# A change to a kernel

A Trainium2 kernel in raw Bass. Each change is traced through the code before it is run; then its result is given, and at the end why.

## The inputs

From the reference program:

~~~python
D_MODEL = 1024
BATCH = 1
SEQ = 512
DEPTH = 1
HEAD_DIM = 64
LRU_WIDTH = D_MODEL // 2
LRU_BLOCKS = 8
LRU_BLOCK_DIM = LRU_WIDTH // LRU_BLOCKS
CONV_WIDTH = 4
LRU_C = 8.0
NSA_HEADS = D_MODEL // 128
NSA_KV_HEADS = 2
NSA_GROUP = NSA_HEADS // NSA_KV_HEADS
NSA_WIDTH = NSA_HEADS * HEAD_DIM
NSA_KV_WIDTH = NSA_KV_HEADS * HEAD_DIM
CMP_LEN = 32
CMP_STRIDE = 16
SLC_LEN = 64
N_SELECT = 16
WINDOW = 512
SLC_Q_CHUNK = 32
FOX_HEADS = D_MODEL // 128
FOX_WIDTH = FOX_HEADS * HEAD_DIM
Q_BLOCK = 128
D_MIX = LRU_WIDTH + NSA_WIDTH + FOX_WIDTH
IN_SPLITS = (LRU_WIDTH, LRU_WIDTH,
             NSA_WIDTH, NSA_KV_WIDTH, NSA_KV_WIDTH, NSA_KV_WIDTH, NSA_KV_WIDTH, NSA_KV_WIDTH, NSA_KV_WIDTH,
             3 * NSA_HEADS, NSA_WIDTH,
             FOX_WIDTH, FOX_WIDTH, FOX_WIDTH, FOX_HEADS, FOX_WIDTH)
D_IN = sum(IN_SPLITS)
IN_OFFSETS = tuple(int(o) for o in np.cumsum(IN_SPLITS)[:-1])
NORM_EPS = 1e-6
NEG_INF = -1e30
FORCE_SCORE = 1e9
def setup_inputs(seed: int = 0) -> dict:
    key = jax.random.key(seed)
    ks = jax.random.split(key, 22)
    f32 = jnp.float32
    def nrm(k, shape, scale):
        return jax.random.normal(k, shape, f32) * scale
    L = DEPTH
    a0 = jax.random.uniform(ks[10], (L, LRU_WIDTH), f32, 0.9, 0.999)
    return {
        'x': nrm(ks[0], (BATCH, SEQ, D_MODEL), 1.0),
        'norm_g': 1.0 + nrm(ks[1], (L, D_MODEL), 0.1),
        'w_in': nrm(ks[2], (L, D_MODEL, D_IN), D_MODEL ** -0.5),
        'w_out': nrm(ks[3], (L, D_MIX, D_MODEL), D_MIX ** -0.5),
        'conv_w': nrm(ks[4], (L, CONV_WIDTH, LRU_WIDTH), CONV_WIDTH ** -0.5),
        'conv_b': nrm(ks[5], (L, LRU_WIDTH), 0.02),
        'lru_wa': nrm(ks[6], (L, LRU_BLOCKS, LRU_BLOCK_DIM, LRU_BLOCK_DIM), LRU_BLOCK_DIM ** -0.5),
        'lru_ba': nrm(ks[7], (L, LRU_WIDTH), 0.1),
        'lru_wx': nrm(ks[8], (L, LRU_BLOCKS, LRU_BLOCK_DIM, LRU_BLOCK_DIM), LRU_BLOCK_DIM ** -0.5),
        'lru_bx': nrm(ks[9], (L, LRU_WIDTH), 0.1),
        'lru_lambda': jnp.log(a0) - jnp.log1p(-a0),
        'nsa_q_g': 1.0 + nrm(ks[11], (L, HEAD_DIM), 0.1),
        'nsa_k_g': 1.0 + nrm(ks[12], (L, 3, HEAD_DIM), 0.1),
        'cmp_pe_k': nrm(ks[13], (L, CMP_LEN, HEAD_DIM), 0.1),
        'cmp_pe_v': nrm(ks[14], (L, CMP_LEN, HEAD_DIM), 0.1),
        'cmp_wk': nrm(ks[15], (L, CMP_LEN, HEAD_DIM, HEAD_DIM), (CMP_LEN * HEAD_DIM) ** -0.5),
        'cmp_wv': nrm(ks[16], (L, CMP_LEN, HEAD_DIM, HEAD_DIM), (CMP_LEN * HEAD_DIM) ** -0.5),
        'nsa_gate_b': nrm(ks[17], (L, 3 * NSA_HEADS), 0.1),
        'fox_q_g': 1.0 + nrm(ks[18], (L, HEAD_DIM), 0.1),
        'fox_k_g': 1.0 + nrm(ks[19], (L, HEAD_DIM), 0.1),
        'fox_f_b': 2.0 + nrm(ks[20], (L, FOX_HEADS), 0.5),
    }
def setup_inputs(seed=0):
    import zlib
    import numpy as np
    out = dict(_drawn_inputs(seed))
    spreads = {}
    factors = {'conv_b': 3.551,
     'lru_ba': 8.0,
     'lru_bx': 8.0,
     'nsa_q_g': 8.0,
     'nsa_k_g': 8.0,
     'cmp_pe_k': 8.0,
     'cmp_pe_v': 3.499,
     'nsa_gate_b': 8.0,
     'fox_q_g': 5.491,
     'fox_k_g': 5.369}
    for name, (base, spread) in spreads.items():
        noise = np.random.default_rng([zlib.crc32(name.encode()), seed]).standard_normal(out[name].shape)
        drawn = base * np.exp(spread * noise) if base else spread * noise
        out[name] = jnp.asarray(drawn.astype(out[name].dtype))
    for name, factor in factors.items():
        out[name] = (out[name] * factor).astype(out[name].dtype)
    return out
~~~

## The kernel

This version passes the check below. Parts that the changes do not touch are left out, as marked.

~~~python
from contextlib import ExitStack
import numpy as np
import concourse.bass as bass
from concourse import mybir
F32 = mybir.dt.float32
F32R = mybir.dt.float32r
BF16 = mybir.dt.bfloat16
ACT = mybir.ActivationFunctionType
ALU = mybir.AluOpType
AX = mybir.AxisListType
P = 128
SEQ, D = 512, 1024
HD = 64
KT = D // P
NT = SEQ // P
LRU_T = 512 // P
HEADS = 8
KVH = 2
GROUP = HEADS // KVH
CMP_LEN, CMP_STRIDE = 32, 16
N_CMP = (SEQ - CMP_LEN) // CMP_STRIDE + 1
CMP_PAD = 32
CONV = 4
D_MIX = 1536
ET = D_MIX // P
EPS = 1e-6
NEG = -1e30
CHUNKS = ([("u", j) for j in range(4)] + [("kc", 0), ("vc", 0), ("ks", 0), ("kw", 0)]
          + [("nq", j) for j in range(4)] + [("vn", j) for j in range(3)] + [("zl", j) for j in range(4)]
          + [("fq", j) for j in range(4)] + [("fk", 0), ("vf", 0), ("vf", 1)] + [("fk", j) for j in range(1, 4)]
          + [("vf", 2), ("vf", 3)] + [("zn", j) for j in range(4)] + [("zf", j) for j in range(4)])
N_IN = len(CHUNKS)
N_STREAM = N_IN + ET
AT = {x: c for c, x in enumerate(CHUNKS)}
NORMED = [c for c, (kind, _) in enumerate(CHUNKS) if kind in ("ks", "kw", "nq", "fq", "fk")]
TOKEN_MAJOR = {"vn": 3, "vf": 2}
FG_W = HEADS + 3 * HEADS
VN_W = 2 * KVH * HD + FG_W
VN_P = VN_W // TOKEN_MAJOR["vn"]
NSA_END = AT["zl", 3] + 1
FOX_END = AT["zn", 3] + 1
RAW, HL = 3, 4
AHEAD = 3
T_LAG, V_LAG = 5, 7
VISITS = {0: (0,), 3: tuple(range(1, NT))}
TILES = (1, 2, 0, 0, 3, 1, 2, 3)
S_RING, P_RING, M_RING, R_RING = 4, 6, 8, 4
KEYS = 3 * P
PT_W = (NT - 1) * KEYS + NT * P
MIDDLE = 3
COLS = {"u": 0, "zl": 512, "nq": 1024, "kc": 1536, "vc": 1664, "ks": 1792, "vs": 1920, "kw": 2048, "vw": 2176,
        "gl": 2304, "zn": 2328, "fq": 2840, "fk": 3352, "vf": 3864, "fl": 4376, "zf": 4384}
CH = {}
_at = 0
for _n, _w in (("norm_g", KT), ("conv_w", CONV * LRU_T), ("conv_b", LRU_T), ("ba", LRU_T), ("bx", 2 * LRU_T),
               ("lam", LRU_T), ("nq_g", 1), ("kcmp_g", 1), ("ks_g", 1), ("kw_g", 1), ("fq_g", 1), ("fk_g", 1),
               ("fg_b", FG_W), ("pe_k", CMP_LEN // 2), ("pe_v", CMP_LEN // 2)):
    CH[_n] = _at
    _at += _w
CH_W = _at
IDENT, BLOCK, CAUSAL, CMPMASK, CONST_W = 0, P, 2 * P, 3 * P, 3 * P + NT * CMP_PAD
# ... lines 62 to 67 stand in the diff
X_PARTS = KT
QUARTER = P // NT
WARM_UP = 12
HALF = D // 2
GATES_AT = {("u", 2): 0, ("u", 3): 1, ("kc", 0): 3}
GAIN = {"ks": "ks_g", "kw": "kw_g", "nq": "nq_g", "fq": "fq_g", "fk": "fk_g"}
def program(nc, xT, x_tok, w_in, w_out, chan, const, lru_w, cmp_w, out):
    ctx = ExitStack()
    with ctx:
        def sem(name):
            return ctx.enter_context(nc.semaphore(name))
        def sb(name, shape, dt=F32, where=ctx):
            return where.enter_context(nc.sbuf_tensor(name, shape, dt))
        raw = sb("raw", [P, RAW, D])
        sb("wh_gap", [P, 16])
        wh = sb("wh", [P, HL, D], F32R)
        wl = sb("wl", [P, HL, D], F32R)
        cst = sb("cst", [P, CONST_W])
        chn = sb("chn", [P, CH_W])
        ident, block_mean = (cst[:, o:o + P] for o in (IDENT, BLOCK))
        mask_row = sb("mask_row", [P, SEQ])
        ones = mask_row[:, SEQ - P:]
        c_rows = sb("c_rows", [P, SEQ], F32R)
        log_f = c_rows[96:96 + HEADS, :].bitcast(F32)
        rstd_bc = sb("rstd_bc", [P, SEQ])
        rstd_col = sb("rstd_col", [P, NT])
        y_lru = sb("y_lru", [P, LRU_T, SEQ])
        gates = sb("gates", [P, NT, FG_W])
        qr = sb("qr", [P, 2, SEQ])
        sq = sb("sq", [P, SEQ])
        std = sb("std", [P, SEQ])
        work = sb("work", [P, SEQ])
        small = sb("small", [P, 8])
        eps1, eps64, one1, half_eps = small[:, 0:1], small[:, 1:2], small[:, 2:3], small[:, 3:5]
        csp = sb("csp", [P, 2, LRU_T])
        negmax = sb("negmax", [P, M_RING])
        rsum = sb("rsum", [P, R_RING, 2])
        rcp = sb("rcp", [P, R_RING, 2])
        k_cmp = sb("k_cmp", [HD, KVH, CMP_PAD])
        v_nsa = sb("v_nsa", [P, NT, VN_W])
        fg = v_nsa[:, :, VN_W - FG_W:]
        o_nsa = sb("o_nsa", [P, HEADS // 2, SEQ])
        k_cmp_parts = sb("k_cmp_parts", [P, KVH, 2, CMP_PAD], F32R)
        k_cmp_h, k_cmp_l = k_cmp_parts[:, :, 0, :], k_cmp_parts[:, :, 1, :]
        v_cmp = sb("v_cmp", [HD, KVH, CMP_PAD])
        v_blocks = sb("v_blocks", [P, KVH, GROUP * HD])
        cmp_stat = sb("cmp_stat", [P, 3, HEADS])
        with ExitStack() as v:
            xh = sb("xh", [P, KT, SEQ], F32R, v)
            xl = sb("xl", [P, KT, SEQ], F32R, v)
            with ExitStack() as m:
# ... lines 119 to 125 left out
                with ExitStack() as w:
                    u_pad, xc, tau, ig = ([None] * LRU_T for _ in range(4))
# ... lines 128 to 151 left out
            with ExitStack() as m:
                yh = sb("yh", [P, ET, SEQ], F32R, m)
                yl = sb("yl", [P, ET, SEQ], F32R, m)
        with ExitStack() as v:
            x_res = sb("x_res", [P, NT, D], F32, v)
            y_out = sb("y_out", [P, NT, D], F32, v)
        bank = [ctx.enter_context(nc.psum_tensor(f"bank{i}", [P, SEQ], F32)) for i in range(8)]
        PROJ = (bank[6], bank[0], bank[1])
        AUX_A, AUX_B, MEAN = bank[2], bank[3], bank[4]
        NORM_W = bank[5]
        SCORE = (bank[4], bank[5], bank[6], bank[0])
        PT = (bank[7], bank[1])
        PTB = len(PT)
        OUT = (bank[2], bank[3])
# ... lines 166 to 204 left out
        out_sum, out_ready, res_loaded, stored = sem("out_sum"), sem("out_ready"), sem("res_loaded"), sem("stored")
# ... lines 206 to 216 left out
        def proj_bank(unit):
            first = max(proj_units(c) for c in (0, NSA_END, FOX_END) if proj_units(c) <= unit)
            return PROJ[(unit - first) % len(PROJ)]
# ... lines 220 to 234 left out
        def half_of(s):
            return slice(s * HD, (s + 1) * HD)
        def const_rows(s):
            return slice((1 - s) * HD, (1 - s) * HD + 3)
        def query_and_ones(h):
            if h // 2 in Q_SLOT:
                return wl[:, Q_SLOT[h // 2] % HL, h % 2 * SEQ:(h % 2 + 1) * SEQ]
# ... lines 242 to 255 left out
        def wait_slot(eng, c):
            k = c - HL
# ... lines 258 to 268 left out
        def scores_of(u):
            group, h, b, _ = unit(u)
# ... lines 271 to 274 left out
        def low_query(u):
            group, h, _, _ = unit(u)
# ... lines 277 to 284 left out
        def out_of(w):
            group, i, _ = pairs[w]
# ... lines 287 to 323 left out
        def steps(first, last):
            return [(s, (lambda u: u if first <= u < last else None)) for s in range(first, last + V_LAG + PAIR_UNITS)]
        def values_step(first, last, s):
            w, r = divmod(s - V_LAG - PAIR_UNITS, PAIR_UNITS)
            return (w, VISITS[r]) if r in VISITS and first <= w * PAIR_UNITS < last else None
# ... lines 329 to 332 left out
        def _(sp):
            def load_w(c):
                if c >= N_STREAM:
                    return
                if c >= RAW:
                    sp.wait_ge(wl_ready, c - RAW + 1)
                src = (w_in[c] if c < N_IN else w_out[c - N_IN])[:, 0:width(c)]
                sp.dma_start(raw[:, c % RAW, 0:width(c)], src).then_inc(raw_loaded[c % RAW], 16)
            def stack(c):
                n = nth_normed(c)
                sp.wait_ge(h_ready, 2 * n + 2)
                sp.wait_ge(l_ready, n + 1)
                for s in range(2):
                    own, other = half_of(s), half_of(1 - s)
                    planes = key_planes(c, s)
                    for plane in planes[:1] if CHUNKS[c][0] == "fk" else planes:
                        sp.dma_start(plane[other, :].bitcast(F32), plane[own, :].bitcast(F32)).then_inc(stacked, 16)
            def place_queries(i):
                sp.wait_ge(h_ready, 2 * nth_normed(AT["fq", i]) + 2)
                if i == 0:
                    sp.wait_ge(cmp_prod, 2)
                elif i in Q_SLOT:
                    sp.wait_ge(fox_consts, 4)
                    sp.wait_ge(proj_done, proj_units(Q_SLOT[i] - HL + 1))
                else:
                    sp.wait_ge(s_ready, NSA_UNITS + PAIR_UNITS)
                for s in range(2):
                    own, other = half_of(s), half_of(1 - s)
                    dst = query_and_ones(2 * i + s)
                    sp.dma_start(dst[own, :].bitcast(F32), q_fox[own, 2 * i + s, :].bitcast(F32)).then_inc(q_placed[i], 16)
                    if i in Q_SLOT:
                        sp.dma_start(dst[other, :].bitcast(F32), q_first[other, s, :].bitcast(F32)).then_inc(q_placed[i], 16)
            def place_zeros():
                sp.wait_ge(cmp_prod, 2)
                sp.wait_ge(fox_consts, 4)
                for s in range(2):
                    other = half_of(1 - s)
                    sp.dma_start(kl_fox[other, s::2, :].bitcast(F32),
                                 q_first[other, s:s + 1, :].bitcast(F32).broadcast_to([HD, HEADS // 2, SEQ])
                                 ).then_inc(zeros_placed, 16)
            def place_c(i):
                sp.wait_ge(c_ready, 1)
                sp.wait_ge(zeros_placed, 32)
                for h in (2 * i, 2 * i + 1):
                    sp.dma_start(kl_fox[const_rows(h % 2), h, :].bitcast(F32),
                                 c_rows[h:h + 65:32, :].bitcast(F32)).then_inc(c_placed[i], 16)
            def pair_up(i):
                sp.wait_ge(proj_read, proj_units(AT["kc" if i == 0 else "vc", 0]) + 1)
                for g in range(KVH):
                    half = slice(g * HD, (g + 1) * HD)
                    sp.dma_start(kv_pair[0:HD, i, g, :], kv_cm[half, i, :]).then_inc(kv_shifted[i], 16)
                    sp.dma_start(kv_pair[HD:P, i, g, 0:SEQ - 1], kv_cm[half, i, 1:SEQ]).then_inc(kv_shifted[i], 16)
            for i in range(X_PARTS):
                part = slice(i * KT // X_PARTS, (i + 1) * KT // X_PARTS)
                sp.dma_start(x_raw[:, part, :], xT[:, part, :]).then_inc(x_loaded[i], 16)
            load_w(1)
            load_w(2)
            sp.dma_start(cst[:, :], const).then_inc(const_loaded, 16)
            load_w(3)
            sp.wait_ge(xl_ready, KT)
            sp.dma_start(lru_w_sb[:, :, :, :], lru_w).then_inc(lru_w_loaded, 16)
            sp.dma_start(cmp_w_sb[:, :, :, :], cmp_w).then_inc(cmp_w_loaded, 16)
            for c in range(4, N_STREAM + 6):
                if c == N_IN - 1:
                    place_c(0)
                load_w(c)
                if c == N_IN:
                    for i in range(1, HEADS // 2):
                        place_c(i)
                        place_queries(i)
                k = c - 5
                if 0 <= k < N_IN:
                    if CHUNKS[k][0] in ("kc", "vc"):
                        pair_up(0 if CHUNKS[k][0] == "kc" else 1)
                k = c - STACK_LAG
                if 0 <= k < N_IN and CHUNKS[k][0] in ("ks", "kw", "fk"):
                    stack(k)
                if k == AT["fq", 0]:
                    place_queries(0)
                if k == AT["vf", 3]:
                    place_zeros()
# ... lines 414 to 425 stand in the diff
            nc.gpsimd.memset(eps1, EPS)
            nc.gpsimd.memset(half_eps[:, 0:1], -0.5 * EPS)
            nc.gpsimd.memset(half_eps[:, 1:2], -32 * EPS)
            nc.gpsimd.memset(eps64, 64 * EPS)
            nc.gpsimd.memset(one1, 1.0).then_inc(small_consts, 1)
            nc.gpsimd.memset(ones, 1.0).then_inc(ones_ready, 1)
            nc.gpsimd.memset(mask_row[:, 0:SEQ - P], 0.0)
            nc.gpsimd.memset(tile_sel, 0.0).then_inc(sel_set, 1)
            pool.wait_ge(sel_set, 1)
            for t in range(NT):
                nc.gpsimd.memset(tile_sel[t * QUARTER:t * QUARTER + 1, t, :], 1.0).then_inc(sel_set, 1)
            pool.wait_ge(sel_set, NT + 1)
            nc.gpsimd.memset(k_cmp[:, :, :], 0.0)
            nc.gpsimd.memset(v_cmp[:, :, :], 0.0).then_inc(small_consts, 1)
            nc.gpsimd.memset(kv_pair[:, :, KVH, :], 0.0).then_inc(pe_placed, 1)
            pool.wait_ge(pe_placed, 1)
            pool.wait_ge(chan_loaded, 16)
            for i, name in enumerate(("pe_k", "pe_v")):
                nc.gpsimd.tensor_copy(kv_pair[:, i, KVH, 0:CMP_LEN:2],
                                      chn[:, CH[name]:CH[name] + CMP_LEN // 2]).then_inc(pe_placed, 1)
            pool.wait_ge(xl_ready, KT)
            pool.wait_ge(x_sq, len(VECTOR_SQUARES))
            pool.wait_ge(x_sq_act, len(ACT_SQUARES))
            for j in range(LRU_T):
                nc.gpsimd.memset(u_pad[j][:, 0:CONV - 1], 0.0).then_inc(pad_ready, 1)
            def scale_probs(first, last):
                for u in range(first, last):
                    group, h, b, t = unit(u)
                    q, n = u // 2, (t + 1) * P
                    pool.wait_ge(rcp_ready, q + 1)
                    p = probs_of(u, 0, n)
                    gate = gates[:, t, HEADS + 3 * h + b:HEADS + 3 * h + b + 1] if group == "nsa" else one1
                    nc.gpsimd.tensor_scalar(p, p, rcp[:, q % R_RING, u % 2:u % 2 + 1], gate,
                                            ALU.mult, ALU.mult).then_inc(p_scaled, 1)
            pool.wait_ge(gates_ready, 1)
            scale_probs(0, NSA_UNITS)
            scale_probs(NSA_UNITS, UNITS)
        @block.scalar
        def _(act):
            link = chain(lambda: act, "act_chain")
            def split_ahead(c):
                if c + AHEAD != AT["vn", 2]:
                    split(c + AHEAD)
            def split(c):
                if c >= N_STREAM:
                    return
                act.wait_ge(raw_loaded[c % RAW], 16 * (c // RAW + 1))
                wait_slot(act, c)
                act.activation(wh[:, c % HL, 0:width(c)], raw[:, c % RAW, 0:width(c)], ACT.Copy).then_inc(wh_ready, 1)
# ... lines 475 to 524 left out
            def norm_high(c):
                kind, j = CHUNKS[c]
                if c in NORMED:
# ... lines 528 to 531 left out
                    for s in range(2):
                        high, _ = operand_parts(c, s)
# ... lines 534 to 550 left out
            def read_tokens(c, first, last):
# ... lines 552 to 554 left out
                for t in range(first, last):
# ... lines 556 to 623 left out
            def attention(first, last):
                for s, inside in steps(first, last):
# ... lines 626 to 634 left out
                    if first > 0 and s == last + T_LAG:
# ... lines 636 to 647 left out
            act.activation(wh[:, 0, 0:HALF], raw[:, 0, 0:HALF], ACT.Copy).then_inc(wh_half, 1)
            high_x(1)
            act.wait_ge(raw_loaded[0], 16)
            act.activation(wh[:, 0, HALF:D], raw[:, 0, HALF:D], ACT.Copy).then_inc(wh_ready, 1)
# ... lines 652 to 667 left out
            for c in range(NSA_END):
# ... lines 669 to 686 left out
                if c == AT["vn", 0]:
                    norm_seeds(c - 1)
                    act.wait_ge(k_cmp_n, 1)
                    for half in (slice(0, HD), slice(HD, P)):
                        act.activation(k_cmp_h[half], k_cmp[:, :, :], ACT.Copy).then_inc(k_cmp_hr, 1)
# ... lines 692 to 713 left out
                    lru_sigmoids(1)
                if c + AHEAD == AT["vn", 1]:
                    split(AT["vn", 2])
                if c == AT["kc", 0]:
                    lru_sigmoids(2)
                if c == AT["vc", 0]:
                    lru_sigmoids(3)
                    lru_roots(range(LRU_T - 1))
                    lru_inverses((0, 1))
                if c >= 1:
                    norm_high(c - 1)
                if c == AT["nq", 0]:
                    act.wait_ge(cmp_evac, 1)
                    act.activation(k_cmp_sq[:, :, :], k_cmp[:, :, :], ACT.Square).then_inc(cmp_sq, 1)
                if c == AT["nq", 2]:
                    act.wait_ge(cmp_mean, 1)
                    rsqrt_seed(AUX_A[0:HD, 0:KVH * CMP_PAD].rearrange("p (g n) -> p g n", g=KVH), 1.0,
                               k_cmp_y[:, :, :], k_cmp_sq[:, :, :], k_cmp_w[:, :, :], HD).then_inc(cmp_std, 1)
            attention(0, NSA_UNITS)
            for c in range(NSA_END, FOX_END):
                norm_seeds(c - 1)
                if c < FOX_END - 1:
                    split(c + AHEAD)
                before(c)
                read_tokens(c, 0, MIDDLE)
                norm_high(c - 1)
                read_tokens(c, MIDDLE, NT)
                if c == AT["vf", 0]:
                    lru_roots((LRU_T - 1,))
                    lru_inverses((LRU_T - 1,))
                if c == AT["fk", 1]:
                    place_log()
                if c == AT["zn", 0]:
                    zeros_and_ones()
                if c == AT["vf", 3]:
                    zl_sigmoid(LRU_T - 1)
                if CHUNKS[c][0] == "zn" and c < FOX_END - 1:
                    z_gate(c)
            act.preload_act_table_set("natural_log_exp_and_others")
            attention(NSA_UNITS, UNITS)
            z_gate(FOX_END - 1)
            act.wait_ge(s_ready, UNITS)
            for c in range(FOX_END, N_IN):
                i = c - FIRST_Z
                older_high(i)
                split(c + AHEAD)
                z_gate(c)
                if i > 4:
                    fox_high(i - 1)
# ... lines 763 to 768 stand in the diff
            def ch(name, j=0):
                return chn[:, CH[name] + j:CH[name] + j + 1]
            def evac(c):
                kind, j = CHUNKS[c]
                unit = proj_units(c)
                if c >= 1 and CHUNKS[c - 1][0] in TOKEN_MAJOR:
                    dve.wait_ge(proj_read, unit)
                dve.wait_ge(proj_done, unit + 1)
                if kind == "u":
                    dst = u_pad[j][:, CONV - 1:]
                elif kind == "zl":
                    dst = y_lru[:, j, :]
                elif kind in ("kc", "vc"):
                    dst = kv_cm[:, 0 if kind == "kc" else 1, :]
                elif kind in ("zn", "zf"):
                    i = c - FIRST_Z
                    dst = z_raw(i)
                    if i == 0:
                        dve.wait_ge(l_ready, len(NORMED))
                    elif 2 <= i < 4:
                        dve.wait_ge(y_ready, i - 1)
                    elif i == 4:
                        dve.wait_ge(pT_ready, UNITS)
                else:
                    n = nth_normed(c)
                    dst = qr[:, n % 2, :]
                    if n >= 2:
                        dve.wait_ge(l_ready, n - 1)
                dve.tensor_tensor(dst, proj_bank(unit)[:, :], rstd_bc[:, :], ALU.mult).then_inc(proj_read, 1)
            def before(c):
                kind, j = CHUNKS[c]
                if kind in TOKEN_MAJOR:
                    return
                evac(c)
                if kind == "u":
                    for k in range(1, CONV):
                        if k == 1:
                            dve.wait_ge(conv_first, j + 1)
                        ins = dve.scalar_tensor_tensor(xc[j][:, :], u_pad[j][:, k:k + SEQ],
                                                       ch("conv_w", k * LRU_T + j), xc[j][:, :], ALU.mult, ALU.add)
                        if k < CONV - 1:
                            link(ins)
                        else:
                            ins.then_inc(conv_done, 1)
            def split_low(c):
                if c >= N_STREAM:
                    return
                dve.wait_ge(wh_ready, c + 1)
                cols = slice(0, width(c))
                dve.tensor_tensor(wl[:, c % HL, cols], raw[:, c % RAW, cols], wh[:, c % HL, cols].bitcast(F32),
# ... lines 819 to 826 left out
            def norm(c):
                kind, j = CHUNKS[c]
                if c in NORMED:
# ... lines 830 to 832 left out
                    link(dve.scalar_tensor_tensor(std[:, :], work[:, :], 1.5, std[:, :], ALU.add, ALU.mult))
# ... lines 834 to 843 left out
            def gate_sums():
                dve.wait_ge(proj_read, proj_units(AT["vn", 2]))
                bias = chn[:, CH["fg_b"]:CH["fg_b"] + FG_W].unsqueeze(1).broadcast_to([P, NT, FG_W])
                dve.tensor_tensor(fg[:, :, :], fg, bias, ALU.add).then_inc(fg_sum, 1)
            def branch_gates():
                dve.wait_ge(fg_act, 1)
                link(dve.tensor_scalar(gates[:, :, HEADS:], gates[:, :, HEADS:], 1.0, None, ALU.add))
# ... lines 851 to 877 left out
            def lru_tail(j, half):
                t, h, g, d = tau[j][:, :], u_pad[j][:, 0:SEQ], ig[j][:, :], xc[j][:, :]
                if half == 0:
                    dve.wait_ge(lru_seed, j + 1)
                    dve.wait_ge(lru_ixs, j + 1)
                    link(dve.scalar_tensor_tensor(h, t, 1.0, d, ALU.add, ALU.mult))
# ... lines 884 to 887 left out
                dve.tensor_tensor_scan(h, t, g, 0.0, ALU.mult, ALU.add).then_inc(lru_h, 1)
            def lru_tails(c):
                for i, step in enumerate(TAIL_AT):
                    if step == c:
                        lru_tail(i // 2, i % 2)
            def cmp_out(i):
# ... lines 894 to 896 left out
                link(dve.tensor_tensor(pe_sum, early[:, KVH, 0:1], late[:, KVH, 1:2], ALU.add))
                dve.scalar_tensor_tensor((k_cmp if i == 0 else v_cmp)[:, :, 0:N_CMP], early[:, 0:KVH, 0:N_CMP], pe_sum,
                                         late[:, 0:KVH, 1:N_CMP + 1], ALU.add, ALU.add).then_inc(cmp_evac, 1)
# ... lines 900 to 911 left out
            def cmp_norm():
# ... lines 913 to 915 left out
                link(dve.scalar_tensor_tensor(ky, ks, 1.5, ky, ALU.add, ALU.mult))
                dve.scalar_tensor_tensor(kc, kc, ch("kcmp_g")[0:HD], ky, ALU.mult, ALU.mult).then_inc(k_cmp_n, 1)
            def cmp_low():
                dve.wait_ge(k_cmp_hr, 2)
                for half in (slice(0, HD), slice(HD, P)):
                    dve.tensor_tensor(k_cmp_l[half], k_cmp[:, :, :], k_cmp_h[0:HD].bitcast(F32),
                                      ALU.subtract).then_inc(k_cmp_ready, 1)
            def cmp_probs(t):
# ... lines 924 to 932 left out
                link(dve.tensor_tensor(p3, s4[:, :, 1, :], mask.unsqueeze(1).broadcast_to([P, HEADS, CMP_PAD]),
                                       ALU.add))
                link(dve.tensor_tensor(p3, p3, s4[:, :, 0, :], ALU.add))
# ... lines 936 to 949 left out
                link(dve.tensor_reduce(sm, p3, AX.X, ALU.add))
# ... lines 951 to 978 left out
            def older_low(i):
                for e in older_outputs(i):
                    dst, src = output_tile(e)
                    dve.wait_ge(yh_ready, split_outputs(e))
                    dve.tensor_tensor(dst(yl), src, dst(yh).bitcast(F32), ALU.subtract).then_inc(yl_ready, 1)
            def fox_low(i):
                dve.wait_ge(yh_ready, split_outputs(LRU_T + i))
                dve.tensor_tensor(yl[:, LRU_T + i, :], z_raw(i), yh[:, LRU_T + i, :].bitcast(F32),
                                  ALU.subtract).then_inc(yl_ready, 1)
            def finish_pair(w):
# ... lines 989 to 993 left out
                if group == "nsa":
                    if i == 0:
                        dve.wait_ge(cmp_o_read, NT)
                    dve.tensor_tensor(o_nsa[:, i, :], o, o_nsa[:, i, :], ALU.add).then_inc(pair_done, 1)
                else:
                    dve.tensor_copy(o_fox[:, i, :], o).then_inc(pair_done, 1)
            def attention(first, last):
                for s, inside in steps(first, last):
                    if inside(s) is not None:
# ... lines 1003 to 1007 left out
                        dve.tensor_tensor_reduce(scores, scores, mask_row[:, SEQ - n:], scale=-1.0, scalar=3.0e38,
                                                 op0=ALU.add, op1=ALU.min,
                                                 accum_out=negmax[:, s % M_RING:s % M_RING + 1])\
                           .then_inc(max_ready, 1)
                    if first > 0 and s == last + 1:
# ... lines 1013 to 1028 left out
                    if first == 0 and s == last + T_LAG:
                        split_low(NSA_END + 1)
                    if s == last + T_LAG:
                        split_low((NSA_END if first == 0 else FOX_END) - 1 + AHEAD)
                    v = values_step(first, last, s - 1)
# ... lines 1034 to 1042 left out
            dve.tensor_tensor(wl[:, 0, 0:HALF], raw[:, 0, 0:HALF], wh[:, 0, 0:HALF].bitcast(F32),
# ... lines 1044 to 1046 left out
            dve.tensor_tensor(wl[:, 0, HALF:D], raw[:, 0, HALF:D], wh[:, 0, HALF:D].bitcast(F32),
# ... lines 1048 to 1058 left out
            link(dve.tensor_tensor(csp[:, 0, :], csp[:, 0, :], csp[:, 1, :], ALU.add))
# ... lines 1060 to 1062 left out
            dve.scalar_tensor_tensor(rms, rms_w, 1.5, rms, ALU.add, ALU.mult).then_inc(rms_ready, 1)
# ... lines 1064 to 1097 left out
                    for j in range(LRU_T - 1):
                        scale_input(j)
                    lru_tails(c)
                    continue
                if c >= 1:
                    norm(c - 1)
                if c + AHEAD != AT["vn", 2]:
                    split_low(c + AHEAD)
                if c >= 1:
                    low_parts(c - 1)
                if c + AHEAD == AT["vn", 1]:
                    split_low(AT["vn", 2])
                if c == AT["nq", 3]:
                    cmp_norm()
                lru_tails(c)
            attention(0, NSA_UNITS)
            for c in range(NSA_END, FOX_END):
                before(c)
                norm(c - 1)
                low_parts(c - 1)
                if c == AT["fk", 0]:
                    gate_input(LRU_T - 1)
                if c == AT["vf", 1]:
                    scale_input(LRU_T - 1)
                lru_tails(c)
                if c == AT["vf", 3]:
                    zl_gate(LRU_T - 1)
                    lru_output(LRU_T - 1)
                if c == FIRST_Z + 1:
                    forget_gates()
                if c == FOX_END - 2:
                    split_low(c + AHEAD)
                if CHUNKS[c][0] == "zn" and c < FOX_END - 2:
                    z_times_o(c)
                if c < FOX_END - 2:
                    split_low(c + AHEAD)
            attention(NSA_UNITS, UNITS)
            dve.wait_ge(s_ready, UNITS)
            for c in range(FOX_END, N_IN):
                i = c - FIRST_Z
                evac(c)
                z_times_o(c - 1)
                older_low(i)
                split_low(c + AHEAD)
                if i > 4:
                    fox_low(i - 1)
            z_times_o(N_IN - 1)
            fox_low(7)
# ... lines 1146 to 1157 stand in the diff
                kind, j = CHUNKS[c]
                slot = c % HL
                if kind in TOKEN_MAJOR:
                    n = TOKEN_MAJOR[kind]
                    if j % n:
                        return
                    pe.wait_ge(wl_ready, c + n)
                    hi, lo = (w[:, slot:slot + n, 0:width(c)].rearrange("p s (k c) -> p k s c", k=KT) for w in (wh, wl))
                    for t in range(NT):
                        unit = proj_units(c) + t
                        wait_bank(pe, unit)
                        dst = proj_bank(unit)[:, 0:n * width(c) // KT].rearrange("p (s c) -> p s c", s=n)
                        toks = slice(t * P, (t + 1) * P)
                        for k in range(KT):
                            pe.matmul(dst, xh[:, k, toks], hi[:, k], start=(k == 0), stop=False)
                            pe.matmul(dst, xh[:, k, toks], lo[:, k], start=False, stop=False)
                            mm = pe.matmul(dst, xl[:, k, toks], hi[:, k], start=False, stop=(k == KT - 1))
                        mm.then_inc(proj_done, 1)
                        if t == 0:
                            head_mean(c - 1)
                    return
                unit = proj_units(c)
                wait_bank(pe, unit)
                dst = proj_bank(unit)[:, :]
                if c == 0:
                    first_chunk(dst)
                    return
                if c == 1:
                    second_chunk(dst)
                    return
                pe.wait_ge(wl_ready, c + 1)
                for k in range(KT):
                    if k == KT // 2 and c == AT["kc", 0]:
                        gates_of(2)
                    if k == KT // 2 + 1 and c - 1 in NORMED:
                        head_mean(c - 1)
                    if k == 2 and c == AT["zl", 0]:
                        cmp_scores(0)
                    if k == KT // 2 - 1 and c == AT["zl", 1]:
                        cmp_transpose(0)
                    hi, lo = wh[:, slot, k * P:(k + 1) * P], wl[:, slot, k * P:(k + 1) * P]
                    pe.matmul(dst, hi, xh[:, k, :], start=(k == 0), stop=False)
                    pe.matmul(dst, hi, xl[:, k, :], start=False, stop=False)
                    mm = pe.matmul(dst, lo, xh[:, k, :], start=False, stop=(k == KT - 1))
                mm.then_inc(proj_done, 1)
            def first_chunk(dst):
                hi, lo = ([w[:, 0, k * P:(k + 1) * P] for k in range(KT)] for w in (wh, wl))
                pe.wait_ge(wh_half, 1)
                for k in range(2):
# ... lines 1207 to 1213 left out
                for k in range(2, KT):
# ... lines 1215 to 1222 left out
                    mm = pe.matmul(dst, hi[k], xl[:, k, :], start=False, stop=(k == KT - 1))
                mm.then_inc(proj_done, 1)
            def second_chunk(dst):
                hi, lo = ([w[:, 1, k * P:(k + 1) * P] for k in range(KT)] for w in (wh, wl))
# ... lines 1227 to 1233 left out
                for k in range(3, KT):
# ... lines 1235 to 1240 left out
                    mm = pe.matmul(dst, lo[k], xh[:, k, :], start=False, stop=(k == KT - 1))
                mm.then_inc(proj_done, 1)
            def x_sums():
# ... lines 1244 to 1246 left out
                for k in range(KT):
                    for t in range(NT):
                        mm = pe.matmul(MEAN[t * QUARTER:(t + 1) * QUARTER, 0:P], ones[:, 0:QUARTER],
                                       x_square(k)[:, t * P:(t + 1) * P], start=(k == 0), stop=(k == KT - 1))
                mm.then_inc(x_sum, 1)
# ... lines 1252 to 1264 left out
            def gates_of(j):
# ... lines 1266 to 1270 left out
                for i in range(2):
                    for b in range(2):
                        own, dst = half_of(b), half_of(b if i == 0 else 1 - b)
                        mm = pe.matmul(gate_banks(j)[i][dst, :], lru_w_sb[own, i, j, :], xc[j][own, :],
                                       start=True, stop=True)
                mm.then_inc(lru_gates, 1)
            def compress(i):
# ... lines 1278 to 1280 left out
                for j in range(CMP_STRIDE // 2):
                    mm = pe.matmul(half_windows(i), cmp_w_sb[:, i, j, :], kv_pair[:, i, :, 2 * j::CMP_STRIDE],
                                   start=(j == 0), stop=(j == CMP_STRIDE // 2 - 1))
                mm.then_inc(cmp_prod, 1)
            def cmp_scores(t):
# ... lines 1286 to 1292 left out
                for h in range(HEADS):
                    dst = SCORE[t % 2][:, 2 * h * CMP_PAD:2 * (h + 1) * CMP_PAD].rearrange("p (i n) -> p i n", i=2)
                    mm = pe.matmul(dst, q_nsa[:, h, t * P:(t + 1) * P], k_cmp_parts[:, h // GROUP, :, :],
                                   start=True, stop=True)
                mm.then_inc(cmp_s, 1)
            def cmp_transpose(t):
# ... lines 1299 to 1303 left out
                for g in range(KVH):
                    mm = pe.transpose(PT[0][:, g * P:(g + 1) * P], qr[:, t % 2, g * P:(g + 1) * P], ident)
                mm.then_inc(cmp_pT, 1)
            def cmp_values(t):
# ... lines 1308 to 1312 left out
                for i in range(HEADS // 2):
                    g, r = divmod(i, GROUP // 2)
                    mm = pe.matmul(OUT[t % 2][:, i * P:(i + 1) * P], v_blocks[:, g, r * P:(r + 1) * P],
                                   std[:, g * P:(g + 1) * P], start=True, stop=True)
                mm.then_inc(cmp_o, 1)
            def unit_scores(u):
                group, h, _, t = unit(u)
# ... lines 1320 to 1338 left out
            def unit_transpose(u):
# ... lines 1340 to 1342 left out
                for j in range(unit(u)[3] + 1):
                    cols = slice(j * P, (j + 1) * P)
                    mm = pe.transpose(PT[u % PTB][:, cols], probs_of(u, j * P, (j + 1) * P), ident)
                mm.then_inc(pT_ready, 1)
            def pair_values(w, tiles):
# ... lines 1348 to 1357 left out
                for j in tiles:
                    for side in range(2):
                        weights = pT[:, w % 2, side, 0:NT * KEYS].rearrange("p (t k) -> p t k", t=NT)
                        moving = weights[:, j:NT, j * P:(j + 1) * P] if j < NT - 1 else pT[:, w % 2, side, PT_W - P:PT_W]
                        mm = pe.matmul(OUT[o % 2][half_of(side), j * P:SEQ], values_of(w, side)[:, j, :], moving,
                                       start=(b != 2 and j == 0), stop=(b != 1 and j == NT - 1))
                    mm.then_inc(av_done, 1)
            def attention(first, last):
                for s, inside in steps(first, last):
# ... lines 1367 to 1374 left out
                    v = values_step(first, last, s)
# ... lines 1376 to 1380 left out
            for c in range(NSA_END):
# ... lines 1382 to 1388 left out
                    compress(1)
                    pe.wait_ge(cmp_sq, 1)
                    pe.matmul(AUX_A[0:HD, 0:KVH * CMP_PAD], block_mean[0:HD, 0:HD],
                              k_cmp_sq[:, :, :].rearrange("p g n -> p (g n)"), start=True, stop=True)\
                        .then_inc(cmp_mean, 1)
                if c == AT["nq", 3]:
                    pe.wait_ge(cmp_evac, 2)
                    for g in range(KVH):
                        mm = pe.transpose(AUX_B[0:CMP_PAD, g * HD:(g + 1) * HD], v_cmp[:, g, :], ident[0:HD, 0:HD])
                    mm.then_inc(v_cmp_T, 1)
                if CHUNKS[c][0] == "zl":
                    t = CHUNKS[c][1]
                    if t == 1:
                        cmp_values(0)
                    if t > 0:
                        cmp_transpose(t)
                    if t < NT - 1:
                        cmp_scores(t + 1)
                    if 0 < t < NT - 1:
                        cmp_values(t)
            attention(0, NSA_UNITS)
            for c in range(NSA_END, FOX_END):
                if c == NSA_END + 2:
                    wait_pT(pe, NSA_UNITS - 1)
                if c > NSA_END:
                    project(c)
                if c == AT["fk", 0]:
                    wait_pT(pe, NSA_UNITS - 2)
                    pe.wait_ge(log_ready, 1)
                    pe.wait_ge(gates_ready, 1)
                    pe.transpose(PT[0][:, 0:P], gates[:, :, :].rearrange("p t c -> p (t c)"), ident).then_inc(log_T, 1)
            pe.wait_ge(l_ready, len(NORMED))
            pe.wait_ge(stacked, 16 * stack_copies(len(NORMED)))
            pe.wait_ge(normed, len(NORMED))
            attention(NSA_UNITS, UNITS)
            for c in range(FOX_END, N_IN):
                if c == FOX_END + 2:
                    wait_pT(pe, UNITS - 1)
                if c > FOX_END:
                    project(c)
            for e in range(ET):
                c = N_IN + e
                pe.wait_ge(wl_ready, c + 1)
                pe.wait_ge(yl_ready, split_outputs(e))
                for n, t in enumerate(OUT_ORDER):
                    if e == 0 and t == 1:
                        pe.wait_ge(pair_done, HEADS)
                    if e == 0 and t == 0:
                        pe.wait_ge(proj_read, proj_units(N_IN) - 1)
                    if e == 0 and t == 3:
                        pe.wait_ge(proj_read, proj_units(N_IN))
                    toks = slice(t * P, (t + 1) * P)
                    for half in range(2):
                        dst = bank[2 * t + half][:, :]
                        cols = slice(half * 512, (half + 1) * 512)
                        pe.matmul(dst, yh[:, e, toks], wh[:, c % HL, cols], start=(e == 0), stop=False)
                        pe.matmul(dst, yh[:, e, toks], wl[:, c % HL, cols], start=False, stop=False)
                        mm = pe.matmul(dst, yl[:, e, toks], wh[:, c % HL, cols], start=False, stop=(e == ET - 1))
                        if e == ET - 1:
                            mm.then_inc(out_sum, 1)
                if e < ET - 1:
                    mm.then_inc(w_used, 1)
def pack(x, norm_g, w_in, w_out, conv_w, conv_b, lru_wa, lru_ba, lru_wx, lru_bx, lru_lambda, nsa_q_g, nsa_k_g,
         cmp_pe_k, cmp_pe_v, cmp_wk, cmp_wv, nsa_gate_b, fox_q_g, fox_k_g, fox_f_b):
    f = np.float32
    w = w_in[0]
    chunks = np.zeros((N_IN, P, KT, P), f)
    for c, (kind, j) in enumerate(CHUNKS):
        if kind == "vn":
            cols = np.concatenate([w[:, COLS[x]:COLS[x] + n]
                                   for x, n in (("vs", P), ("vw", P), ("fl", HEADS), ("gl", 3 * HEADS))], axis=1)
            cols = cols[:, j * VN_P:(j + 1) * VN_P].reshape(KT, P, VN_P).transpose(1, 0, 2)
            chunks[c].reshape(P, D)[:, 0:KT * VN_P] = cols.reshape(P, KT * VN_P)
            continue
        o = COLS[kind] + j * P
        chunks[c] = w[:, o:o + P].reshape(KT, P, P).transpose(1, 0, 2)
    chan = np.zeros((P, CH_W), f)
    def put(name, a):
        a = np.asarray(a)
        chan[0:a.shape[0], CH[name]:CH[name] + a.shape[1]] = a
    put("norm_g", norm_g[0].reshape(KT, P).T)
    put("conv_w", conv_w[0].reshape(CONV * LRU_T, P).T)
    for name, a in (("conv_b", conv_b), ("ba", lru_ba), ("lam", lru_lambda)):
        put(name, a[0].reshape(LRU_T, P).T)
    put("bx", np.tile(lru_bx[0].reshape(2 * LRU_T, HD).T, (2, 1)))
    for name, a in (("nq_g", nsa_q_g[0]), ("kcmp_g", nsa_k_g[0, 0]), ("ks_g", nsa_k_g[0, 1]), ("kw_g", nsa_k_g[0, 2]),
                    ("fq_g", fox_q_g[0]), ("fk_g", fox_k_g[0])):
        put(name, np.concatenate([a, a])[:, None])
    put("fg_b", np.tile(np.concatenate([fox_f_b[0], nsa_gate_b[0]]), (P, 1)))
    for name, a in (("pe_k", cmp_pe_k), ("pe_v", cmp_pe_v)):
        put(name, a[0].reshape(CMP_LEN // 2, 2, HD).transpose(1, 2, 0).reshape(P, CMP_LEN // 2))
    lru = np.stack([a[0].reshape(LRU_T, 2, HD, HD).transpose(1, 2, 0, 3).reshape(P, LRU_T, HD)
                    for a in (lru_wa, lru_wx)], axis=1)
    cmp = np.stack([a[0].reshape(2, CMP_STRIDE // 2, 2, HD, HD).transpose(2, 3, 1, 0, 4)
                    .reshape(P, CMP_STRIDE // 2, 2 * HD) for a in (cmp_wk, cmp_wv)], axis=1)
    return {
        "xT": x[0].T.reshape(KT, P, SEQ).transpose(1, 0, 2),
        "x_tok": x[0].reshape(NT, P, D).transpose(1, 0, 2),
        "w_in": chunks.reshape(N_IN, P, D),
        "w_out": w_out[0].reshape(ET, P, D),
        "chan": chan, "const": constants(), "lru_w": lru, "cmp_w": cmp,
    }
def constants():
    c = np.zeros((P, CONST_W), np.float32)
    i = np.arange(P)
    c[:, IDENT:IDENT + P] = np.eye(P)
    c[:, BLOCK:BLOCK + P] = (i[:, None] // HD == i[None, :] // HD) / HD
    c[:, CAUSAL:CAUSAL + P] = np.where(i[None, :] > i[:, None], NEG, 0.0)
    n = np.arange(CMP_PAD)
    for t in range(NT):
# ... lines 1499 to 1515 left out
~~~

## The check

Each version is built for the chip and then run in the instruction-level simulator with its race detector on. The run must end, and the outputs must be finite and agree with the reference within bounds. A version can fail by a data race, a semaphore race, a deadlock, NaN or inf, wrong values, a read of memory that it has not written, or a refusal by the build. The simulator fills memory that was never written with NaN and refuses most reads of bytes that still belong to an earlier tile. The race detector takes semaphore waits and drains, with what follows from them, as order. Queue order serves between TensorE's matmuls and transposes, except in the row-tile case below; on another engine it does not order a compute instruction's write after an earlier compute instruction's read, whatever the distance. It also counts as data races, when nothing orders them, two engines on one PSUM bank and 32-partition quadrant, reads included; two matmuls from different row tiles of one tiling mode into one bank and quadrant; and two Pool instructions in which different Q7 cores both read or both write the same 16 partitions, the cores being counted from each operand's start partition. A wait on an engine's compute instruction covers its earlier compute instructions. Most reads of SBUF or PSUM bytes last written under another tensor's name are refused, padding included.

## Change 1, to the kernel above

~~~diff
--- before.py
+++ after.py
@@ -62,6 +62,9 @@
 FIRST_Z = AT["zn", 0]
 TAIL_AT = (AT["ks", 0], AT["kw", 0], AT["nq", 0], AT["nq", 1], AT["nq", 2], AT["vn", 0], AT["vf", 2], AT["vf", 2])
 OUT_ORDER = (2, 1, 0, 3)
+OUT_HALVES = [(t, half) for t in OUT_ORDER for half in range(2)]
+OUT_PIECES = ([(t, half, slice(half * 512, (half + 1) * 512)) for t, half in OUT_HALVES[:-1]]
+              + [OUT_HALVES[-1] + (slice(first, first + 256),) for first in (512, 768)])
 Q_SLOT = {1: N_IN - 2, 2: N_IN - 1}
 STACK_LAG = 6
 ACT_SQUARES, VECTOR_SQUARES = (0, 1, 2, 3, 4, 5), (6, 7)
@@ -414,12 +417,10 @@
                 if c == N_IN + 4:
                     sp.wait_ge(proj_done, proj_units(N_IN))
                     sp.dma_start(x_res[:, :, :], x_tok).then_inc(res_loaded, 16)
-            for n, t in enumerate(OUT_ORDER):
-                for half in range(2):
-                    cols = slice(half * 512, (half + 1) * 512)
-                    sp.wait_ge(out_ready, 2 * n + half + 1)
-                    sp.dma_start(out[t * P:(t + 1) * P, cols], y_out[:, t, cols]).then_inc(stored, 16)
-            sp.wait_ge(stored, 16 * 2 * NT)
+            for i, (t, _, cols) in enumerate(OUT_PIECES[:-1]):
+                sp.wait_ge(out_ready, i + 1)
+                sp.dma_start(out[t * P:(t + 1) * P, cols], y_out[:, t, cols]).then_inc(stored, 16)
+            sp.wait_ge(stored, 16 * len(OUT_PIECES))
         @block.gpsimd
         def _(pool):
             nc.gpsimd.memset(v_blocks[:, :, :], 0.0).then_inc(zeros_ready, 1)
@@ -763,6 +764,9 @@
             fox_high(7)
             for e in range(ET):
                 split(N_IN + e + AHEAD)
+            t, _, cols = OUT_PIECES[-1]
+            act.wait_ge(out_ready, len(OUT_PIECES))
+            act.dma_start(out[t * P:(t + 1) * P, cols], y_out[:, t, cols]).then_inc(stored, 16)
         @block.vector
         def _(dve):
             link = chain(lambda: dve, "dve_chain")
@@ -1146,12 +1150,11 @@
             for e in range(ET):
                 split_low(N_IN + e + AHEAD)
             dve.wait_ge(res_loaded, 16)
-            for n, t in enumerate(OUT_ORDER):
-                for half in range(2):
-                    dve.wait_ge(out_sum, 2 * n + half + 1)
-                    cols = slice(half * 512, (half + 1) * 512)
-                    dve.tensor_tensor(y_out[:, t, cols], bank[2 * t + half][:, :], x_res[:, t, cols],
-                                      ALU.add).then_inc(out_ready, 1)
+            for i, (t, half, cols) in enumerate(OUT_PIECES):
+                if i < 2 * NT:
+                    dve.wait_ge(out_sum, i + 1)
+                dve.tensor_tensor(y_out[:, t, cols], bank[2 * t + half][:, cols.start - 512 * half:cols.stop - 512 * half],
+                                  x_res[:, t, cols], ALU.add).then_inc(out_ready, 1)
         @block.tensor
         def _(pe):
             def project(c):
~~~

### Trace

1. The diff, hunk by hunk.
- Hunk 1: new lists `OUT_HALVES` (8 pairs) and `OUT_PIECES` (9 triples `(t, half, cols)`); the last half is cut into two slices of 256 columns.
- Hunk 2 (SP): the store loop runs over `OUT_PIECES[:-1]`; touches `out_ready`, `stored`, `out`, `y_out`; the final wait becomes `16 * len(OUT_PIECES)`.
- Hunk 3 (ScalarE): one new wait on `out_ready` and one new `act.dma_start` from `y_out` to `out`, incrementing `stored`.
- Hunk 4 (VectorE): the residual add runs over 9 pieces; touches `out_sum`, `out_ready`, `bank[0..7]`, `x_res`, `y_out`.

2. The lists, with `OUT_ORDER = (2, 1, 0, 3)`.
`OUT_HALVES` = (2,0), (2,1), (1,0), (1,1), (0,0), (0,1), (3,0), (3,1).
`OUT_HALVES[:-1]` gives pieces 0 to 6, with columns 0:512 or 512:1024.
`OUT_HALVES[-1] + (slice(first, first + 256),)` is tuple plus tuple: piece 7 = (3, 1, 512:768), piece 8 = (3, 1, 768:1024).
`len(OUT_PIECES)` = 9. Is any output element missed or written twice? Tiles 2, 1, 0 have both halves; tile 3 has 0:512, 512:768, 768:1024. All 512 × 1024 elements appear once.

3. The producer, unchanged. In the last trip `e == ET - 1` = 11, TensorE loops `for n, t in enumerate(OUT_ORDER)` and `for half in range(2)`, with `mm.then_inc(out_sum, 1)` on the closing matmul of `bank[2 * t + half]`. The Trainium skill, page "PSUM — Partial Sum Buffer", states that matmuls start and complete in program order. The values of `out_sum` therefore mean: 1 bank 4, 2 bank 5, 3 bank 2, 4 bank 3, 5 bank 0, 6 bank 1, 7 bank 6, 8 bank 7. The total is 8.

4. VectorE waits: `if i < 2 * NT: dve.wait_ge(out_sum, i + 1)`, with `2 * NT` = 8.
- i = 0: waits 1, t = 2, half = 0, bank 4.
- i = 1: waits 2, bank 5.
- i = 4: waits 5, t = 0, half = 0, bank 0.
- i = 7: waits 8, t = 3, half = 1, bank 7.
- i = 8: no wait, bank 7 again.
Each bank matches step 3. Could piece 8 ask for a ninth increment and hang? The guard skips it, so the highest value waited for is 8, which TensorE reaches.
Does piece 8 read bank 7 before its accumulation ends? It stands behind the wait `out_sum >= 8` in the same VectorE stream, and that wait covers the last matmul of the kernel. The read is ordered after the write by that wait.

5. The PSUM slice `[:, cols.start - 512 * half:cols.stop - 512 * half]`.
- i = 0: 0:512. i = 1: 512 − 512 : 1024 − 512 = 0:512.
- i = 7: 0:256, against `x_res[:, 3, 512:768]` and `y_out[:, 3, 512:768]`.
- i = 8: 256:512, against columns 768:1024.
The matmul wrote output columns 512:1024 into bank 7 columns 0:512 (`cols = slice(half * 512, (half + 1) * 512)`), so bank column 256 is output column 768. All three operands are [128, 256] fp32, one input from PSUM and one from SBUF, output in SBUF, all starting at partition 0. The byte offset 1024 in the bank is a multiple of 4. Values and shapes agree.

6. Two engines on one bank? While VectorE reads the bank of piece i, TensorE may still write later banks, which are different ones. Pieces 7 and 8 both read bank 7 from VectorE alone, after TensorE has finished. ScalarE's new instruction is a DMA between SBUF and DRAM and names no PSUM operand.

7. Neighbours on VectorE. Piece 7 writes `y_out[:, 3, 512:768]`, piece 8 writes `y_out[:, 3, 768:1024]`: disjoint bytes. Neither reads what the other writes; their inputs are bank 7 and `x_res`, ordered by `dve.wait_ge(res_loaded, 16)`. With no wait between them there is still no dependence to protect. `y_out` may reuse the bytes of `xh`, `xl`, `yh`, `yl`; piece 8 writes a subset of the range that the old eighth add wrote behind the same `out_sum >= 8`, so every earlier matmul read of those bytes is covered by that wait.

8. `out_ready` now counts to 9, one per piece, from VectorE alone, whose queue is strict FIFO.
SP: i = 0 waits 1 and stores rows 256:384, columns 0:512; i = 4 waits 5, rows 0:128; i = 7 waits 8, rows 384:512, columns 512:768.
ScalarE: `act.wait_ge(out_ready, len(OUT_PIECES))` waits 9, then stores rows 384:512, columns 768:1024.
Does SP's store 7 overlap what piece 8 is still writing? It reads columns 512:768 only, and piece 8 writes 768:1024. Does ScalarE read unwritten `y_out`? Value 9 is the increment attached to piece 8 itself. Can a different increment satisfy any of these waits? One in-order incrementer gives each value one meaning.

9. Is a DMA from ScalarE legal? The Trainium skill, page "DMA: Bandwidth & Descriptors", names SP and ACT as the two HWDGE issuers for plain copies. This one is fp32 to fp32, no cast, 128 partitions, contiguous runs of 1024 bytes.

10. `stored` is now incremented from two queues. The same page warns that with several DMAs in flight on one semaphore, an intermediate count can be filled by a later DMA's early completions. Is there an intermediate wait? The only printed wait is `sp.wait_ge(stored, 16 * len(OUT_PIECES))` = 144. The increments are 8 × 16 = 128 from SP and 16 from ScalarE, total 144. Only all nine completions reach it, whatever their order. The nine destinations in `out` are disjoint by step 2.

11. A cycle through ScalarE's new wait? It is the last thing in that stream, after `split(N_IN + e + AHEAD)` for e = 0 to 11. VectorE needs `wh_ready` from those splits and TensorE needs `wl_ready`; all are issued before the new wait. SP's final wait depends on ScalarE's DMA, and nothing follows it. The chain runs one way: splits, matmuls, `out_sum` 8, `out_ready` 9, ScalarE DMA, `stored` 144.

12. Removed blocks. The old SP waits `out_ready` 1 to 8 remain as `i + 1`; the old VectorE waits `out_sum` 1 to 8 remain likewise; the final `stored` wait moved from 128 to 144 with the count. No buffer or semaphore is added.

13. Weighing. No step found a fault: indices cover the output once, the counts 8, 9 and 144 each match their increments, and no cycle forms. The riskiest new access is ScalarE's DMA read of `y_out[:, 3, 768:1024]`, closed by `act.wait_ge(out_ready, len(OUT_PIECES))`; next is piece 8's read of bank 7, closed by `dve.wait_ge(out_sum, i + 1)` at i = 7. The version is expected to pass.

Verdict before the run: it passes the check (chance of passing: 93 in 100).

### Result

The version passed the check. It also gave the right result on a Trainium2 chip.

## Why change 1 passed

A near version failed with a data race:

~~~text
PsumBankConflict: PSUM bank conflict (core 0): DVE READ(bank7) and the earlier PE WRITE(bank7) both use PSUM bank 7, partitions 0-31, and nothing orders them: the earlier instruction is PE instruction #2030 and engine DVE is only synchronized with PE instructions through #2027.
Prior Instruction I-5476 :  PE Matmult out=[dt.float32@bank7_set+256:[[512, 128], [1, 256]]] in=[dt.float32r@wh_set+2816:[[4096, 128], [1, 256]], dt.float32r@yl_set+6016:[[6144, 128], [1, 128]]] start_tensor_calc=False stop_tensor_calc=True tile_size=(128, 128) tile_position=(0, 0)  update:S[out_sum]++1
[cut]
~~~

From that version to this one (the hunks that bear on the fault; 2 others are left out):

~~~diff
--- before.py
+++ after.py
@@ -1149,5 +1152,6 @@
             dve.wait_ge(res_loaded, 16)
             for i, (t, half, cols) in enumerate(OUT_PIECES):
-                dve.wait_ge(out_sum, i + 1)
+                if i < 2 * NT:
+                    dve.wait_ge(out_sum, i + 1)
                 dve.tensor_tensor(y_out[:, t, cols], bank[2 * t + half][:, cols.start - 512 * half:cols.stop - 512 * half],
                                   x_res[:, t, cols], ALU.add).then_inc(out_ready, 1)
@@ -1438,11 +1442,10 @@
                         pe.wait_ge(proj_read, proj_units(N_IN))
                     toks = slice(t * P, (t + 1) * P)
-                    pieces = OUT_PIECES if e == ET - 1 else [x + (slice(x[1] * 512, (x[1] + 1) * 512),) for x in OUT_HALVES]
-                    for _, half, cols in (x for x in pieces if x[0] == t):
-                        dst = bank[2 * t + half][:, cols.start - 512 * half:cols.stop - 512 * half]
+                    for half in range(2):
+                        dst = bank[2 * t + half][:, :]
+                        cols = slice(half * 512, (half + 1) * 512)
                         pe.matmul(dst, yh[:, e, toks], wh[:, c % HL, cols], start=(e == 0), stop=False)
                         pe.matmul(dst, yh[:, e, toks], wl[:, c % HL, cols], start=False, stop=False)
-                        mm = pe.matmul(dst, yl[:, e, toks], wh[:, c % HL, cols], start=False,
-                                       stop=(e == ET - 1 and cols.stop == (half + 1) * 512))
+                        mm = pe.matmul(dst, yl[:, e, toks], wh[:, c % HL, cols], start=False, stop=(e == ET - 1))
                         if e == ET - 1:
                             mm.then_inc(out_sum, 1)
~~~

The fragile place is `bank[7]`, which VectorE now reads in two slices, 0:256 and 256:512. TensorE still writes each bank whole (`dst = bank[2 * t + half][:, :]`) and increments `out_sum` once per bank, 8 in all. `dve.wait_ge(out_sum, i + 1)` at i = 7 asks for 8, the kernel's last matmul, so both reads come after every write to that bank; `if i < 2 * NT` spares piece 8 a ninth increment that never arrives.

The near version cut the last trip's matmuls by `OUT_PIECES` as well, giving 9 increments. Value 8 then meant only columns 0:256 of bank 7, and three more matmuls into 256:512 were still unordered. The message names the last of them: I-5476, writing `bank7_set+256` with 256 columns and `update:S[out_sum]++1`, PE instruction #2030, while DVE was synchronized only through #2027, three earlier. The VectorE read is cut from the message; the waits identify it as piece 7, since piece 8 waited there for value 9, the increment on I-5476 itself. Piece 7's columns 0:256 are disjoint from the write.

The deciding rule is in the message and in the Trainium skill, page "PSUM — Partial Sum Buffer": two engines on one bank and 32-partition quadrant collide even at different columns, so PSUM is guarded by bank, not by address. The near version on a chip: not run.

The trace in hindsight. Steps 3, 4 and 6 decided it: `out_sum` totals 8, value 8 belongs to the closing matmul of bank 7, and both slices are read behind that wait with TensorE finished. The near version's conflict confirms that this was the real risk; step 13 named the same wait and bank, for piece 8's read rather than piece 7's, but ranked it second, behind ScalarE's DMA. Step 7 (that the `out_sum` wait covers the earlier users of the bytes under `y_out`) and step 10 ("only printed wait" on `stored`) rested partly on left-out lines. The pass settles both for the checker, and the chip run gave the right result with `stored` counted to 144 from two queues.

To carry over. When an evacuation of one PSUM bank is cut into column slices, check that the wait before the first slice covers the last matmul into that whole bank and quadrant, not only into its own columns, and recount the producer's increments against the highest value waited for.
